# A change to a kernel

A Trainium2 kernel in raw Bass. Each change is traced through the code before it is run; then its result is given, and at the end why.

## The inputs

From the reference program:

~~~python
D_MODEL = 1024
BATCH = 1
SEQ = 512
DEPTH = 2
DEC_BATCH = 8
DEC_SEQ = 1
PAST_LEN = 2048
PAGE_SIZE = 128
MIX_HALF = D_MODEL // 2
SC_WIDTH = MIX_HALF
SC_K = 3
GLA_HEADS = 4
GLA_DV = MIX_HALF // GLA_HEADS
GLA_DK = GLA_DV // 2
GLA_RANK = 16
GLA_TAU = 16.0
GLA_CHUNK = 16
FOX_HEADS = 8
FOX_HD = MIX_HALF // FOX_HEADS
Q_BLOCK = 128
FOX_BIAS_LO = 3.0
FOX_BIAS_HI = 12.0
CF_WIDTH = MIX_HALF
CF_K = 31
D_FF = ((8 * D_MODEL + 3 * 256 - 1) // (3 * 256)) * 256
DN_ALPHA = (2 * DEPTH) ** 0.25
DN_BETA = (8 * DEPTH) ** -0.25
EPS = 1e-5
AB_SPLITS = (SC_WIDTH, SC_WIDTH, SC_WIDTH, GLA_HEADS * GLA_DK, GLA_HEADS * GLA_DK, GLA_HEADS * GLA_DV, GLA_HEADS * GLA_DV, GLA_RANK)
CD_SPLITS = (FOX_HEADS * FOX_HD, FOX_HEADS * FOX_HD, FOX_HEADS * FOX_HD, FOX_HEADS, CF_WIDTH, CF_WIDTH)
F32 = jnp.float32
kernel_name = 'hybrid_conv_gla_fox_conformer_step'
~~~

The reference program's inputs, by name, type and shape:

~~~text
x_prompt: float32 [1, 512, 1024]
x_sample: float32 [8, 1, 1024]
state_conv_a: float32 [8, 2, 512]
state_gla: float32 [8, 4, 64, 128]
cache_k: float32 [160, 128, 8, 64]
cache_v: float32 [160, 128, 8, 64]
cache_logf: float32 [160, 128, 8]
state_conv_d: float32 [8, 30, 512]
page_table: int32 [8, 16]
ab_w_in: float32 [1024, 3088]
ab_conv_w: float32 [3, 512]
gla_w_gate2: float32 [16, 256]
gla_b_gate: float32 [256]
gla_norm_g: float32 [128]
ab_w_out: float32 [1024, 1024]
cd_w_in: float32 [1024, 2568]
fox_b_f: float32 [8]
cf_conv_w: float32 [31, 512]
cf_conv_b: float32 [512]
cf_ln_g: float32 [512]
cf_ln_b: float32 [512]
cd_w_out: float32 [1024, 1024]
ffn_w_in: float32 [2, 1024, 5632]
ffn_w_out: float32 [2, 2816, 1024]
ln_g: float32 [2, 2, 1024]
ln_b: float32 [2, 2, 1024]
~~~

## The kernel

This version passes the check below. Parts that the changes do not touch are left out, as marked.

~~~python
from contextlib import ExitStack
import numpy as np
import concourse.bass as bass
from concourse import mybir
F32 = mybir.dt.float32
F32R = mybir.dt.float32r
BF16 = mybir.dt.bfloat16
I32 = mybir.dt.int32
ALU = mybir.AluOpType
ACT = mybir.ActivationFunctionType
AX = mybir.AxisListType.X
P = 128
D = 1024
KD = D // P
TP = 512
TS = 8
T = TP + TS
HT = T // 2
NB = 8
# ... lines 20 to 27 left out
CENTERED = (3, 4, 0, 5, 1, 6, 2, 7)
NEG = -1e30
GC = TP // P
# ... lines 31 to 35 left out
TILES_AB = 24
TILES_CD = 20
AB_V, AB_Q, AB_K, AB_CG, AB_HV, AB_BG, AB_G = 0, 4, 6, 8, 12, 16, 20
CD_Q, CD_K, CD_V, CD_GATE, CD_A = 0, 4, 8, 12, 16
_PARAMS = [("ln_g", 32), ("ln_b", 32), ("conv_a", 12), ("conv_d", 124), ("cf_b", 4), ("cf_g", 4), ("cf_lb", 4),
           ("b_gate", 2), ("norm_g", 1), ("b_f", 1), ("w_gate2", 256), ("w_r", 128), ("w_f", 320)]
# ... lines 42 to 46 left out
CONST_AT = {"ident": 0, "ones": 128, "later": 256, "scan": 384, "pick": 896, "causal": 904}
CONST_COLS = 904 + 128
IMASK_COLS = LEVELS * 64 + 128
def bass_hybrid_step(nc, A, O):
    with ExitStack() as ctx:
# ... lines 52 to 54 left out
        def sem(name):
            return ctx.enter_context(nc.semaphore(name))
        TB = T * 4
        x = at("x", [P, KD, T], 0)
        o_xs = KD * TB
        xh = at("xh", [P, KD, T], o_xs, F32R)
        xl = at("xl", [P, KD, T], o_xs + KD * TB, F32R)
# ... lines 62 to 78 left out
        table = keep("table", [1, NB * PAGES], I32)
# ... lines 80 to 83 left out
        conv_a_state = keep("conv_a_state", [P, 4, TS, 2])
        tap_t = at("tap_t", [P, 4 - DVE_TILES, TP], small[0])
        o_lf_pages = small[0]
        lf_pages = keep("lf_pages", [P, PAGES, NB, 8])
        qblk = keep("qblk", [P, 4, NB, 2])
# ... lines 89 to 91 left out
        small_c = keep("small_c", [P, 64])
        small_d = keep("small_d", [P, 64])
        tiny = keep("tiny", [P, 16])
# ... lines 95 to 97 left out
        def par_of(name, w):
            return par[:, PARAM_AT[name]:PARAM_AT[name] + w]
        ident = con[:, 0:128]
# ... lines 101 to 110 left out
        pj = at("pj", [P, TILES_AB, T], o_z)
        o_g = o_z + TILES_AB * TB
        attn = at("attn", [P, GC * 4, P], o_g)
        vtok = at("vtok", [P, GC, 512], o_g + 8192)
        gla_o = at("gla_o", [P, 4, T], o_g + 24576)
        gla_s0 = at("gla_s0", [P, NB, 2, P], o_g + 24576 + 8320)
        assert 24576 + 8320 + 8192 + TILES_AB * TB <= zone
        kwtok = at("kwtok", [P, GC, 256], o_xs)
        gla_s = at("gla_s", [P, GC, 2, P], o_xs + 4096)
        gla_kv = at("gla_kv", [P, NB, 2, P], o_z + AB_V * TB)
# ... lines 121 to 128 left out
        vsam = at("vsam", [NB, 512], o_rstd)
# ... lines 130 to 140 left out
        s_all = at("s_all", [P, NB, 8, PAGES + 1], o_k + 32768)
        decay = at("decay", [P, NB, 8, PAGES], o_k + 32768 + 4352)
        ext_d = at("ext_d", [P, 4, TS, 31], o_k + 32768 + 8448)
        prod_d = at("prod_d", [P, 4, TS, 31], o_xs + 8192)
        vtok2 = at("vtok2", [P, GC, 512], o_xs)
# ... lines 146 to 150 left out
        v_st = [at(f"v_st{i}", [P, GC, P], o) for i, o in enumerate((o_xs + 18432, o_gate_t + TB))]
# ... lines 152 to 159 left out
        ps = ctx.enter_context(nc.psum_tensor("ps", [P, 8, 512], F32))
# ... lines 161 to 168 left out
        x_hi = sem("x_hi")
        x_split = sem("x_split")
        acc_free = [sem(f"acc_free{i}") for i in range(2)]
# ... lines 172 to 190 left out
        hid_hi = sem("hid_hi")
        hid_split = sem("hid_split")
        out_sent = sem("out_sent")
        y_sent = sem("y_sent")
        logf_sent = sem("logf_sent")
        r_sum, r_copied, z_sum, z_pre, z_log, log_a = (sem(n) for n in ("r_sum", "r_copied", "z_sum", "z_pre", "z_log", "log_a"))
        v_turned, v_tok = sem("v_turned"), sem("v_tok")
        lv_diff, lv_exp, lv_qk, lv_scores, lv_kept = (sem(n) for n in ("lv_diff", "lv_exp", "lv_qk", "lv_scores", "lv_kept"))
# ... lines 199 to 206 stand in the diff
        f_sum, f_pre, f_log, f_done, later_in, later_sum, decay_ready, rows_used, q_staged, ks_copied, kt_done, p_staged, v_masked = (
            sem(n) for n in ("f_sum", "f_pre", "f_log", "f_done", "later_in", "later_sum", "decay_ready", "rows_used", "q_staged", "ks_copied",
                          "kt_done", "p_staged", "v_masked"))
        fox_staged, s_ready, neg_max, exp_done, p_ready, p_turned, pt_copied, pv_done, o_evac = (
            sem(n) for n in ("fox_staged", "s_ready", "neg_max", "exp_done", "p_ready", "p_turned", "pt_copied", "pv_done", "o_evac"))
        self_in, self_sum = sem("self_in"), sem("self_sum")
        page_in = [sem(f"page_in{i}") for i in range(4)]
        lf_in = sem("lf_in")
# ... lines 215 to 230 left out
        def _(sp):
# ... lines 232 to 246 left out
            sp.dma_start(conv_a_state[:], A["conv_a_state"]).then_inc(state_in, 16)
            sp.dma_start(gla_s0[:], A["gla_state"]).then_inc(state_in, 16)
# ... lines 249 to 253 left out
            with sp.Fori(0, NB) as i:
# ... lines 255 to 262 left out
            with sp.Fori(NB, 11) as i:
# ... lines 264 to 293 left out
            with sp.Fori(1, NB) as b:
# ... lines 295 to 305 left out
        def _(act):
            own = [0]
            def link(ins):
                own[0] += 1
                ins.then_inc(act_own, 1)
                act.wait_ge(act_own, own[0])
            act.wait_ge(par_in, 32)
            nc.scalar.activation(ident_b[:], ident, ACT.Copy)
            nc.scalar.activation(causal_b[:], con[:, 904:1032], ACT.Copy).then_inc(setup, 1)
            act.wait_ge(setup, 2)
            act.sem_inc(exp_done, 2)
            act.sem_inc(pt_copied, 2)
            act.sem_inc(ks_copied, 2)
# ... lines 319 to 322 left out
            def next_rounded(name, i, j, last):
                s = PH[name][0]
                b = BLOCKS.get(name, KD)
                if last and j >= 4 - SPLIT:
# ... lines 327 to 359 left out
            def split_rows(src, k):
                nc.scalar.activation(xh[:, k, :], src, ACT.Copy).then_inc(x_hi, 1)
            def normalise_d():
                g, b = par_of("cf_g", 4), par_of("cf_lb", 4)
# ... lines 364 to 388 left out
            def normalise_x(idx, split):
# ... lines 390 to 393 left out
                for k in range(KD + 1):
# ... lines 395 to 398 left out
                    if k > 0 and split:
                        act.wait_ge(ln_out, base + k)
                        split_rows(x[:, k - 1, :], k - 1)
            def gate_up(name):
                s, _, _, _ = PH[name]
                m0 = 0 if name == "f0_in" else 22
                def tile(i, j):
                    m = i * 2 + j // 2
                    act.wait_ge(slot_used, i * 4 + (SPLIT + s + j + 1))
                    if j % 2 == 0:
# ... lines 409 to 411 left out
                        nc.scalar.sem_inc(acc_free[0], 1)
# ... lines 413 to 419 left out
            for k in range(KD):
                act.wait_ge(x_in, 32)
                split_rows(x[:, k, :], k)
# ... lines 423 to 426 left out
            def linear_attention(i):
                if i == 0:
                    act.wait_ge(z_sum, 1)
                    for t in range(2):
                        last = nc.scalar.activation(halves(zpre[:, t, :]), ps[:, 4 + 2 * t:6 + 2 * t, 0:HT], ACT.Identity,
                                                    bias=par[:, PARAM_AT["b_gate"] + t:PARAM_AT["b_gate"] + t + 1])
                    link(last)
# ... lines 434 to 436 left out
                elif i == 1:
                    act.wait_ge(v_turned, 1)
                    for c in range(GC):
                        last = nc.scalar.activation(vtok[:, c, :], ps[:, 4 + c, :], ACT.Copy)
                    last.then_inc(v_tok, 1)
                    act.wait_ge(log_a, 1)
                    nc.scalar.activation(tiny[:].rearrange("p (a b) -> p a b", a=2), loga[:, :, TP:T], ACT.Exp).then_inc(sam_decay, 1)
                    level_exps(range(4))
                elif i == 2:
                    act.wait_ge(vsam_turned, 1)
                    nc.scalar.activation(vsam[:], ps[0:NB, 7, :], ACT.Copy).then_inc(vsam_copied, 1)
# ... lines 448 to 454 left out
                else:
                    for j in range(2):
                        act.wait_ge(acc_free[j], TILES_AB // 2 + 1)
                    nc.scalar.activation(pj[:, AB_G:AB_G + 4, :], pj[:, AB_G:AB_G + 4, :], ACT.Silu).then_inc(g_silu, 1)
            product("ab_in", behind=linear_attention)
            act.wait_ge(kw_turned, 1)
            for c in range(GC):
                last = nc.scalar.activation(kwtok[:, c, :], ps[:, 4 + c // 2, 256 * (c % 2):256 * (c % 2) + 256], ACT.Copy)
            last.then_inc(kw_tok, 1)
            for c in range(GC):
                act.wait_ge(o_sum, c + 1)
                nc.scalar.activation(gla_o[:, :, P * c:P * c + P].rearrange("p (a c) t -> p c a t", c=2),
                                     ps[:, 2 * (c % 2):2 * (c % 2) + 2, 0:256].rearrange("p c (a t) -> p c a t", a=2),
                                     ACT.Copy).then_inc(o_copied, 1)
            act.wait_ge(sam_o, 1)
            link(nc.scalar.activation(gla_o[:, :, TP:T].rearrange("p (a c) b -> p c a b", c=2),
                                      ps[:, 0:2, 0:2 * TS].rearrange("p c (a b) -> p c a b", a=2), ACT.Copy))
            act.wait_ge(o_copied, GC)
            nc.scalar.activation(rms_sq[:], gla_o[:], ACT.Square).then_inc(rms_squared, 1)
            act.wait_ge(rms_eps, 1)
# ... lines 475 to 484 stand in the diff
            product_and_squares("f0_out", 1)
            normalise_x(1, True)
            def forget_gates():
                act.wait_ge(f_sum, 1)
                link(nc.scalar.activation(halves(frow[0][:]), ps[0:40, 4:6, 0:HT], ACT.Identity,
                                          bias=par[0:40, PARAM_AT["b_f"]:PARAM_AT["b_f"] + 1]))
                link(nc.scalar.activation(frow[1][:], frow[0][:], ACT.Abs))
# ... lines 492 to 502 left out
            for c in range(GC):
                last = nc.scalar.activation(vtok2[:, c, :], ps[:, c, :], ACT.Copy)
            last.then_inc(v_tok, 1)
            act.wait_ge(acc_free[1], PH["cd_in"][2] // 2 + 10 + 1)
            act.wait_ge(acc_free[0], PH["cd_in"][2] // 2 + 10 + 1)
# ... lines 508 to 510 left out
            def exps(i, u):
# ... lines 512 to 515 left out
                nc.scalar.activation(prob[:, u % 2, 0:P * (tt + 1)], ps[:, u % 2, 0:P * (tt + 1)], ACT.Exp,
                                     bias=tiny[:, u % 2:u % 2 + 1], accum_out=tiny[:, 2 + u % 2:3 + u % 2]).then_inc(exp_done, 1)
# ... lines 518 to 524 left out
            def stage(hp, at_):
                i, one = hp
                pair = i * 2 + one
                if at_ == 1:
                    nc.scalar.activation(q_st[one][:], pj2[:, bass.ds(pair, 1), 0:TP].rearrange("p o n -> p (o n)"),
                                         ACT.Copy, scale=64 ** -0.5)
                elif at_ == 0:
                    nc.scalar.activation(k_st[one][:, 0:TP], pj2[:, bass.ds(pair + CD_K, 1), 0:TP].rearrange("p o n -> p (o n)"),
                                         ACT.Copy)
                elif at_ in (2, 3):
                    h2 = at_ - 2
                    nc.scalar.activation(hsel[one][:, h2, :], hrow[:], ACT.Copy, scale=pick[:, bass.ds(pair * 2 + h2, 1)])
# ... lines 537 to 541 left out
            with act.Fori(0, 2) as i:
                act.wait_ge(pv_done, i * 16 + 2)
                for part in range(5):
                    stage((i, 0), part)
# ... lines 546 to 560 left out
            for k in range(KD):
                split_rows(pj2[:, k if k < 4 else CD_GATE + k - 4, :], k)
# ... lines 563 to 569 left out
        def _(pool):
            def rest(n, j, b):
                pool.wait_ge(w_rounded, n + 1)
                nc.gpsimd.tensor_tensor(wl[:, j % SPLIT, 0:b * P], raw[:, j, 0:b * P],
                                        wh[:, j % SPLIT, 0:b * P].bitcast(F32), ALU.subtract).then_inc(w_rest, 1)
            def next_rest(name, i, j, last):
                s = PH[name][0]
                b = BLOCKS.get(name, KD)
                if last and j >= 4 - SPLIT:
# ... lines 579 to 599 left out
            def hidden(name):
                m0 = 0 if name == "f0_in" else 22
                def tile(i, j):
                    if j % 2 == 1:
                        m = i * 2 + j // 2
                        pool.wait_ge(hid_hi, m0 + m + 1)
                        nc.gpsimd.tensor_tensor(hl[:, bass.ds(m, 1), :].rearrange("p o n -> p (o n)"), hid_t[:],
                                                hh[:, bass.ds(m, 1), :].rearrange("p o n -> p (o n)").bitcast(F32),
                                                ALU.subtract).then_inc(hid_split, 1)
                return tile
            def x_rest(lo):
                for k in range(KD):
                    pool.wait_ge(x_hi, lo + k + 1)
                    nc.gpsimd.tensor_tensor(xl[:, k, :], x[:, k, :], xh[:, k, :].bitcast(F32), ALU.subtract).then_inc(x_split, 1)
            nc.gpsimd.memset(zeros[:], 0.0)
            nc.gpsimd.memset(eps_c[:], EPS).then_inc(setup, 1)
            pool.sem_inc(hid_split, 1)
# ... lines 617 to 623 left out
            pool.wait_ge(conv_a_ready, 1)
            pool.dma_start(O["conv_a_p"], pj[:, AB_CG:AB_CG + 4, TP - 2:TP]).then_inc(out_sent, 16)
            pool.dma_start(O["conv_a_s"], conv_a_state[:]).then_inc(out_sent, 16)
            pool.wait_ge(state_c, GC)
            pool.dma_start(O["gla_p"], gla_s[:, GC - 1]).then_inc(out_sent, 16)
            pool.wait_ge(sam_state, 1)
            pool.dma_start(O["gla_s"], gla_s0[:]).then_inc(out_sent, 16)
# ... lines 631 to 636 left out
            pool.wait_ge(acc_free[1], PH["cd_in"][2] // 2 + 10 + 1)
            pool.wait_ge(acc_free[0], PH["cd_in"][2] // 2 + 10 + 1)
# ... lines 639 to 643 left out
            wd = par_of("conv_d", 4 * CF_TAPS).rearrange("p (t j) -> p t j", j=CF_TAPS)
# ... lines 645 to 648 left out
            with pool.Fori(1, CF_TAPS) as j:
                pool.wait_ge(pool_tap, j * POOL_TILES)
                for t in range(DVE_TILES, 4):
                    nc.gpsimd.tensor_tensor(tap_t[:, t - DVE_TILES, :], upad[:, t, bass.ds(j, TP)],
                                            wd[:, t, bass.ds(j, 1)].to_broadcast([P, TP]), ALU.mult).then_inc(tap_product, 1)
                pool.wait_ge(tap_product, j * POOL_TILES)
                for t in range(DVE_TILES, 4):
                    nc.gpsimd.tensor_tensor(pj2[:, CD_GATE + t, 0:TP], pj2[:, CD_GATE + t, 0:TP], tap_t[:, t - DVE_TILES, :],
                                            ALU.add).then_inc(pool_tap, 1)
# ... lines 658 to 665 left out
        def _(pe):
            pe.sem_inc(slot_used, SPLIT)
            pe.sem_inc(p_turned, 2)
            pe.sem_inc(pv_done, 2)
            pe.sem_inc(pages_free, 4)
            pe.sem_inc(pv_all, 1)
# ... lines 672 to 677 left out
            def product(name, split=None, idx=None, behind_first=None, behind_tile=None, behind_body=None):
                s, slots, t, _ = PH[name]
                def body(i, first_slots=False, behind=None):
                    for j in range(4):
                        n = s + i * 4 + j
                        pe.wait_ge(w_rest, n + 1)
                        if name in BLOCKS:
                            par2, tile, first, lastk = j // 2, t // 2 + i, j % 2 == 0, j % 2 == 1
                            if first:
                                pe.wait_ge(acc_free[par2], tile + 1)
# ... lines 688 to 693 left out
                        else:
                            pe.wait_ge(acc_free[j % 2], t // 2 + i * 2 + j // 2 + 1)
                            out = [ps[:, 2 * (j % 2) + h, 0:HT] for h in range(2)]
                            for k in range(KD):
                                if first_slots and j == 0:
                                    pe.wait_ge(x_split, split + k + 1)
                                mm = three(out, j % 2, k, k, xh, xl, k == 0, k == KD - 1)
# ... lines 701 to 767 left out
            def level_scores(l):
# ... lines 769 to 772 left out
                for u in range(GC * 4):
                    h2, hp, c = u % 2, u // 2 % 2, u // 4
                    r0, place = 64 * h2, 2 * c + hp
                    rows = qk[l % 2][r0:r0 + 64, hp, P * c:P * c + P]
                    bank = 4 + 2 * (l % 2) + h2
# ... lines 778 to 781 left out
            def diagonal_scores(part):
                pe.wait_ge(lv_kept, LEVELS - 1 + part)
                for u in range(8):
                    h2, hp, c = u % 2, u // 2 % 2, 2 * part + u // 4
                    r0, place = 64 * h2, 2 * (c % 2) + hp
                    bank = (4 + 2 * ((LEVELS + part) % 2)) + h2
                    mm = nc.tensor.matmul(ps[:, bank, P * place:P * place + P],
                                          pj[r0:r0 + 64, AB_K + hp, P * c:P * c + P],
                                          pj[r0:r0 + 64, AB_Q + hp, P * c:P * c + P], start=True, stop=True)
                mm.then_inc(lv_scores, 1)
            def linear_attention(i):
# ... lines 793 to 800 left out
                elif i == 1:
                    pe.wait_ge(z_log, 1)
                    for j in range(2):
                        pe.wait_ge(acc_free[j], 2 + 1)
                    for c in range(GC):
                        for h in range(4):
                            mm = nc.tensor.transpose(ps[:, 4 + c, P * h:P * h + P], pj[:, AB_V + h, P * c:P * c + P], ident)
                    mm.then_inc(v_turned, 1)
                elif i == 2:
                    pe.wait_ge(v_tok, 1)
                    for h in range(4):
                        mm = nc.tensor.transpose(ps[0:NB, 7, P * h:P * h + P], pj[:, AB_V + h, TP:T], ident)
                    mm.then_inc(vsam_turned, 1)
                    level_scores(0)
                    pe.wait_ge(vsam_copied, 1)
                    level_scores(1)
                elif i <= 4:
                    level_scores(2 * i - 4)
                    level_scores(2 * i - 3)
                else:
                    level_scores(6)
# ... lines 822 to 827 stand in the diff
                for hp in range(2):
# ... lines 829 to 834 stand in the diff
                for hp in range(2):
# ... lines 836 to 841 stand in the diff
                if c >= 2:
                    pe.wait_ge(o_copied, c - 1)
                for h in range(4):
                    r0, hp = 64 * (h % 2), h // 2
                    out = ps[:, 2 * (c % 2) + h % 2, P * hp:P * hp + P]
                    mm = nc.tensor.matmul(out, vtok[:, c, P * h:P * h + P], attn[:, 8 * (h % 2) + 2 * c + hp, :], start=True, stop=c == 0)
                    if c > 0:
# ... lines 849 to 862 stand in the diff
                for h in range(4):
                    r0, hp = 64 * (h % 2), h // 2
                    mm = nc.tensor.matmul(ps[:, h % 2, TS * hp + b:TS * hp + b + 1], gla_s0[r0:r0 + 64, b, hp, :],
                                          pj[r0:r0 + 64, AB_Q + hp, TP + b:TP + b + 1], start=True, stop=True)
            mm.then_inc(sam_o, 1)
            pe.wait_ge(rms_squared, 1)
            for h in range(4):
                for c in range(GC):
                    nc.tensor.matmul(ps[:, 5, GC * h + c:GC * h + c + 1], rms_sq[:, h, P * c:P * c + P], ones[:, 0:1],
                                     start=True, stop=True)
                mm = nc.tensor.matmul(ps[0:TS, 5, 16 + h:17 + h], rms_sq[:, h, TP:T], ones[:, 0:1], start=True, stop=True)
            mm.then_inc(rms_sum, 1)
            pe.wait_ge(rms_root, 1)
            for h in range(4):
                for c in range(GC):
                    at_ = GC * h + c
                    nc.tensor.matmul(ps[:, h, P * c:P * c + P], small_c[:, at_:at_ + 1].to_broadcast([P, P]), ident,
                                     start=True, stop=True)
                mm = nc.tensor.matmul(ps[:, 4, TS * h:TS * h + TS], small_c[0:TS, 16 + h:17 + h].to_broadcast([TS, P]),
                                      ident[0:TS, 0:TS], start=True, stop=True)
            mm.then_inc(rms_cast, 1)
            product("ab_out", split=KD, idx=0)
            sums(0)
            product("f0_in", split=2 * KD)
            product("f0_out", idx=1)
            sums(1)
            def forget_logits():
                for h in range(2):
                    for k in range(KD):
                        a = PARAM_AT["w_f"] + 40 * k
# ... lines 893 to 895 left out
            def turn_scores(b):
                pe.wait_ge(ks_copied, b + 3)
                pe.wait_ge(s_ready_all, b)
                for s in range(4):
                    mm = nc.tensor.transpose(ps[:, 6, P * s:P * s + P], score_rows[:, P * s:P * s + P], ident)
                mm.then_inc(kt_done, 1)
            def key_slots(i, j, first):
# ... lines 903 to 921 left out
                if first and j == 1:
                    pe.wait_ge(later_in, 1)
                    for h in range(2):
# ... lines 925 to 929 left out
                        mm = nc.tensor.matmul(out.rearrange("p (g n) -> p g n", g=8), ones[0:8, :],
                                              small_b[0:8, None, :].to_broadcast([8, 8, 64]), start=False, stop=True)
                    mm.then_inc(later_sum, 1)
            product("cd_in", split=3 * KD, behind_first=forget_logits, behind_tile=key_slots)
            turn_scores(NB - 1)
            pe.wait_ge(acc_free[0], PH["cd_in"][2] // 2 + 10 + 1)
            pe.wait_ge(acc_free[1], PH["cd_in"][2] // 2 + 10 + 1)
            for c in range(GC):
                for h in range(4):
                    mm = nc.tensor.transpose(ps[:, c, P * h:P * h + P], pj2[:, CD_V + h, P * c:P * c + P], ident)
# ... lines 940 to 943 left out
            nc.tensor.transpose(ps[0:64, 5, 0:P], small_a[:], ident).then_inc(m_turned, 1)
# ... lines 945 to 947 left out
            nc.tensor.matmul(ps[:, 7, 0:64], ones, small_c[:], start=True, stop=True).then_inc(l_sum, 1)
            nc.tensor.matmul(ps[:, 6, 64:128], ones[0:1, :], s_all[0:1, :, :, PAGES].rearrange("p b h -> p (b h)"),
                             start=True, stop=True).then_inc(self_cast, 1)
            def scores(i, u):
                one, h2, tt = u // 8, u // 4 % 2, u % 4
                r0, w = 64 * h2, P * (tt + 1)
# ... lines 954 to 958 left out
                nc.tensor.matmul(out, grow[:, P * tt:P * tt + P], hsel[one][:, h2, 0:w], start=False, stop=False)
                nc.tensor.matmul(ps[:, u % 2, P * tt:w], ident_b[:], causal_b[:], start=False, stop=True).then_inc(s_ready, 1)
            def turned(i, u):
# ... lines 962 to 964 left out
                for c in range(u % 4 + 1):
                    mm = nc.tensor.transpose(ps[:, 2 + u % 2, P * c:P * c + P], prob[:, u % 2, P * c:P * c + P], ident)
                mm.then_inc(p_turned, 1)
            def outputs(i, u):
                one, h2, tt = u // 8, u // 4 % 2, u % 4
                r0 = 64 * h2
# ... lines 971 to 1013 left out
        def _(dve):
            own = [0]
            V = nc.vector
            def link(ins):
                own[0] += 1
                ins.then_inc(dve_own, 1)
                dve.wait_ge(dve_own, own[0])
            for free in (acc_free[0], acc_free[1], hid_ready, o_evac):
                dve.sem_inc(free, 1)
            def acc(j):
                return ps[:, 2 * (j % 2):2 * (j % 2) + 2, 0:HT]
            def copy_tile(name, dst, m, j):
                dve.wait_ge(slot_used, m + (SPLIT + PH[name][0] + 1))
                V.tensor_copy(dst[:, bass.ds(m, 1), :].rearrange("p o (h n) -> p (o h) n", h=2), acc(j))\
                    .then_inc(acc_free[j % 2], 1)
# ... lines 1029 to 1032 left out
            def residual_and_center(name, idx):
                s, slots, t, tiles = PH[name]
                j, base = LN_OF[idx], LN_BASE[idx]
                def add_squares(i):
# ... lines 1037 to 1039 left out
                    V.tensor_tensor(gate_t[:], gate_t[:], hid_t[:], ALU.add).then_inc(ln_added, 1)
                done = 0
                for m in range(tiles):
                    dve.wait_ge(slot_used, SPLIT + s + (m + 1) * slots // tiles)
                    V.scalar_tensor_tensor(out=halves(x[:, m, :]), in0=halves(x[:, m, :]), scalar=ALPHA, in1=acc(m),
                                           op0=ALU.mult, op1=ALU.add).then_inc(acc_free[m % 2], 1)
                    if m > 0:
                        dve.wait_ge(acc_free[m % 2], (t + m) // 2 + 2)
                    if m == 1:
                        dve.wait_ge(acc_free[0], t // 2 + 2)
                        link(V.tensor_tensor(rstd[:], x[:, 0, :], x[:, 1, :], ALU.add))
                    elif m == 2:
                        V.tensor_tensor(rstd[:], rstd[:], x[:, 2, :], ALU.add).then_inc(ln_first, 1)
                    elif m == 4:
                        dve.wait_ge(acc_free[1], (t + 3) // 2 + 2)
                        dve.wait_ge(ln_guess, j + 1)
                    if m >= 4:
                        first = done
                        while done < (3, 5, 7, 8)[m - 4]:
                            k = CENTERED[done]
                            V.scalar_tensor_tensor(out=halves(x[:, k, :]), in0=ps[:, 4:6, 0:HT], scalar=-1.0 / (P * GUESS),
                                                   in1=halves(x[:, k, :]), op0=ALU.mult, op1=ALU.add).then_inc(ln_centered, 1)
                            done += 1
                        if m < 7:
                            dve.wait_ge(ln_centered, base + done)
                            if m == 4:
                                link(V.tensor_tensor(rstd[:], x[:, CENTERED[0], :], x[:, CENTERED[1], :], ALU.add))
                                first = 2
                            for i in range(first, done):
                                last = V.tensor_tensor(rstd[:], rstd[:], x[:, CENTERED[i], :], ALU.add)
                                if i == 6:
                                    last.then_inc(ln_part, 1)
                                else:
                                    link(last)
                            for i in range(max(first, 1) if m > 4 else 1, done):
                                add_squares(i)
            def normalise_x(idx):
# ... lines 1077 to 1080 left out
                def center(k):
                    return V.scalar_tensor_tensor(out=halves(x[:, k, :]), in0=ps[:, 6:8, 0:HT], scalar=-1.0 / D,
                                                  in1=halves(x[:, k, :]), op0=ALU.mult, op1=ALU.add)
                center(0)
                dve.wait_ge(ln_var, idx + 1)
                V.scalar_tensor_tensor(out=halves(rstd[:]), in0=ps[:, 4:6, 0:HT], scalar=1.0 / D, in1=halves(rstd[:]),
                                       op0=ALU.mult, op1=ALU.subtract).then_inc(ln_veps, 1)
                for k in range(1, KD):
                    last = center(k)
                dve.wait_ge(ln_std, idx + 1)
                link(last)
# ... lines 1092 to 1094 left out
            def rest_rows(src, lo):
                for k in range(KD):
                    dve.wait_ge(x_hi, lo + k + 1)
                    V.tensor_tensor(xl[:, k, :], src(k), xh[:, k, :].bitcast(F32), ALU.subtract).then_inc(x_split, 1)
            def normalise_d():
# ... lines 1100 to 1103 left out
                for k in range(n):
                    V.scalar_tensor_tensor(out=halves(src(k)), in0=ps[:, 4:6, 0:HT], scalar=-1.0 / (P * n),
                                           in1=halves(src(k)), op0=ALU.mult, op1=ALU.add).then_inc(ln_centered, 1)
# ... lines 1107 to 1115 left out
            def hidden(name):
                s, _, _, _ = PH[name]
                m0 = 0 if name == "f0_in" else 22
                with dve.Fori(0, 22) as m:
# ... lines 1120 to 1124 left out
                    dve.sem_inc(acc_free[1], 1)
# ... lines 1126 to 1128 left out
            rest_rows(x_rows, 0)
            dve.wait_ge(r_sum, 1)
            V.tensor_copy(halves(r_t[:]), ps[0:16, 4:6, 0:HT]).then_inc(r_copied, 1)
            copy_tiles("ab_in", pj, 0, 4)
            dve.wait_ge(par_in, 32)
            dve.wait_ge(z_log, 1)
            link(V.scalar_tensor_tensor(out=loga[:], in0=zpre[:], scalar=0.0, in1=zexp[:], op0=ALU.min, op1=ALU.subtract))
            V.tensor_scalar(loga[:], loga[:], 1.0 / 16.0, None, ALU.mult).then_inc(log_a, 1)
            dve.wait_ge(log_a, 1)
            for t in range(2):
                last = V.tensor_tensor_scan(gcum[:, t, :], scan_on, loga[:, t, 0:TP], 0.0, ALU.mult, ALU.add)
            link(last)
            copy_tiles("ab_in", pj, 4, 8)
            dve.wait_ge(acc_free[0], 4 + 1)
            dve.wait_ge(acc_free[1], 4 + 1)
            link(V.tensor_scalar(pj[:, AB_Q:AB_Q + 2, :], pj[:, AB_Q:AB_Q + 2, :], 64 ** -0.5, None, ALU.mult))
            dve.wait_ge(state_in, 64)
            def level_diff(l):
# ... lines 1147 to 1149 left out
                mid = g[:, :, half - 1:half].to_broadcast([P, 2 * TP // (2 * half), half])
                V.tensor_tensor(d[:, :, half:], g[:, :, half:], mid, ALU.subtract)
                V.tensor_tensor(d[:, :, 0:half], mid, g[:, :, 0:half], ALU.subtract).then_inc(lv_diff, 1)
            def level_qk(l):
# ... lines 1154 to 1157 left out
                q, k = by_block(pj[:, AB_Q:AB_Q + 2, 0:TP]), by_block(pj[:, AB_K:AB_K + 2, 0:TP])
# ... lines 1159 to 1163 left out
            def level_keep(l):
# ... lines 1165 to 1169 left out
                mask = imask[:, None, 64 * l:64 * l + 64].to_broadcast([P, 16, 64]).rearrange("p u (n b) -> p u n b", b=half)
# ... lines 1171 to 1184 left out
            U, Y = AB_CG, AB_HV
            wa = par_of("conv_a", 12).rearrange("p (t j) -> p t j", j=3)
            def conv_a(part):
                if part == 0:
                    link(V.tensor_tensor(pj[:, U:U + 4, :], pj[:, U:U + 4, :], pj[:, Y:Y + 4, :], ALU.mult))
                elif part == 1:
                    for t in range(4):
                        last = V.tensor_scalar(pj[:, Y + t, :], pj[:, U + t, :], wa[:, t, 2:3], None, ALU.mult)
                    link(last)
                else:
                    s = part - 1
                    for t in range(4):
                        V.scalar_tensor_tensor(out=pj[:, Y + t, s:TP], in0=pj[:, U + t, 0:TP - s], scalar=wa[:, t, 2 - s:3 - s],
                                               in1=pj[:, Y + t, s:TP], op0=ALU.mult, op1=ALU.add)
                        last = V.scalar_tensor_tensor(out=pj[:, Y + t, TP:T], in0=conv_a_state[:, t, :, 2 - s],
                                                      scalar=wa[:, t, 2 - s:3 - s], in1=pj[:, Y + t, TP:T],
                                                      op0=ALU.mult, op1=ALU.add)
                    link(last)
            for i in range(2, 6):
                for j in range(4):
                    copy_tile("ab_in", pj, 4 * i + j, j)
                    if i == 5:
                        conv_a(j)
                l = 2 * i - 4
                level_keep(l)
# ... lines 1210 to 1215 stand in the diff
                if i == 2:
                    next_diff(l + 5)
                if i == 4:
                    dve.wait_ge(lv_qk, LEVELS)
                    V.tensor_tensor(gdiff[:, 0].rearrange("p t (n b) -> p (t n) b", b=P),
                                    g4[:, :, P - 1:P].to_broadcast([P, 8, P]), g4, ALU.subtract).then_inc(kw_diff, 1)
            dve.wait_ge(kw_exp, 1)
            V.tensor_tensor(qk[0][:], pj[:, AB_K:AB_K + 2, 0:TP], gdiff[:, 0], ALU.mult)
            V.tensor_tensor(qk[1][:], pj[:, AB_Q:AB_Q + 2, 0:TP], gdiff[:, 1], ALU.mult).then_inc(kw_ready, 1)
            for part in range(2):
                bank = 4 + 2 * ((LEVELS + part) % 2)
                dve.wait_ge(lv_scores, LEVELS + part + 1)
                dve.wait_ge(lv_kept, LEVELS + part)
# ... lines 1229 to 1238 stand in the diff
                    dve.wait_ge(state_c, c)
                for hp in range(2):
                    for h2 in range(2):
                        r = slice(64 * h2, 64 * h2 + 64)
                        src = ps[r, 4 + c, 256 * hp + P * h2:256 * hp + P * h2 + P]
                        if c == 0:
                            last = V.tensor_copy(gla_s[r, 0, hp, :], src)
                        else:
                            last = V.scalar_tensor_tensor(out=gla_s[r, c, hp, :], in0=gla_s[r, c - 1, hp, :],
# ... lines 1248 to 1279 stand in the diff
            residual_and_center("f0_out", 1)
            normalise_x(1)
            dve.wait_ge(lf_in, 16 * PAGES * NB)
            lfp = lf_pages[:].rearrange("p g b h -> p g (b h)")
            V.memset(lf_later[:, PAGES - 1, :], 0.0)
            link(V.tensor_copy(lf_later[:, PAGES - 2, :], lfp[:, PAGES - 1, :]))
            for g in range(PAGES - 3, -1, -1):
                link(V.tensor_tensor(lf_later[:, g, :], lf_later[:, g + 1, :], lfp[:, g + 1, :], ALU.add))
            copy_tiles("cd_in", pj2, 0, 4)
            for j in range(2):
                dve.wait_ge(acc_free[j], PH["cd_in"][2] // 2 + 2 + 1)
            for h2 in range(2):
                r = slice(64 * h2, 64 * h2 + 64)
                last = V.tensor_scalar(qblk[r, :, :, h2], pj2[r, CD_Q:CD_Q + 4, TP:T], 64 ** -0.5, None, ALU.mult)
            link(last)
# ... lines 1295 to 1302 left out
            link(V.tensor_scalar(t4, e, 1.0, None, ALU.add))
            link(V.scalar_tensor_tensor(out=t5, in0=t4, scalar=-1.0, in1=e, op0=ALU.add, op1=ALU.subtract))
            link(V.reciprocal(t4, t4))
            link(V.tensor_tensor(t5, t5, t4, ALU.mult))
            link(V.tensor_tensor(t5, t5, lf, ALU.subtract))
            link(V.scalar_tensor_tensor(out=lf, in0=z, scalar=0.0, in1=t5, op0=ALU.min, op1=ALU.add))
            dve.sem_inc(f_done, 1)
            link(V.tensor_tensor(small_b[0:8, :].rearrange("p (b h) -> p b h", h=8),
                                 lf[0:8, TP:T][:, :, None].to_broadcast([8, NB, 8]),
                                 ident[0:8, None, 0:8].to_broadcast([8, NB, 8]), ALU.mult))
            dve.sem_inc(later_in, 1)
            link(V.memset(t4[:, 0:TP], 1.0))
            V.tensor_tensor_scan(t5[:, 0:TP], t4[:, 0:TP], lf[:, 0:TP], 0.0, ALU.mult, ALU.add).then_inc(f_done, 1)
            def add_decay(b):
                dve.wait_ge(kt_done, b + 1)
                one = bass.ds(b, 1)
                V.tensor_tensor(s_all[:, one, :, 0:PAGES].rearrange("p o h (s g) -> p (o h) s g", s=4),
                                ps[:, 6, :].rearrange("p (s g c) -> p c s g", s=4, g=4)[:, 0:8],
                                decay[:, one].rearrange("p o h (s g) -> p (o h) s g", s=4), ALU.add).then_inc(s_ready_all, 1)
            def tiles_and_keys(i, first=False, last=False):
                for j in range(4):
# ... lines 1324 to 1331 left out
                    if (j == 1 and not first) or (j == 3 and not last):
# ... lines 1333 to 1336 left out
            tiles_and_keys(4, last=True)
            add_decay(NB - 1)
            a0 = PH["cd_in"][2] // 2 + 10 + 1
            dve.wait_ge(acc_free[0], a0)
            dve.wait_ge(acc_free[1], a0)
            V.tensor_tensor(small_a[:].rearrange("p (a b c) -> p a b c", a=4, b=NB), qblk[:],
                            pj2[:, CD_K:CD_K + 4, TP:T][:, :, :, None].to_broadcast([P, 4, NB, 2]), ALU.mult).then_inc(self_in, 1)
# ... lines 1344 to 1351 left out
            V.tensor_copy(s_all[0:1, :, :, PAGES].rearrange("p b (a c) -> p b a c", a=4),
                          ps[0:1, 5, 0:64].rearrange("p (a b c) -> p b a c", a=4, b=NB)).then_inc(s_ready_all, 1)
            dve.wait_ge(s_ready_all, NB + 1)
# ... lines 1355 to 1358 left out
            link(V.tensor_reduce(small_c[0:64, 0:1], ps[0:64, 5, 0:P], AX, ALU.max))
            V.tensor_scalar(small_b[0:64, :], ident[0:64, 0:64], small_c[0:64, 0:1], None, ALU.mult).then_inc(m_diag, 1)
            dve.wait_ge(m_cast, 1)
            V.tensor_tensor(sa, sa, ps[:, 6, 0:64][:, :, None].to_broadcast([P, 64, PAGES + 1]), ALU.subtract).then_inc(s_shifted, 1)
            dve.wait_ge(d_sig, 1)
            U = CD_GATE
            wd = par_of("conv_d", 4 * CF_TAPS).rearrange("p (t j) -> p t j", j=CF_TAPS)
            link(V.tensor_tensor(pj2[:, U:U + 4, :], pj2[:, U:U + 4, :], pj2[:, CD_A:CD_A + 4, :], ALU.mult))
            V.memset(upad[:, :, 0:U_PAD], 0.0)
            link(V.tensor_copy(upad[:, :, U_PAD:U_PAD + TP], pj2[:, U:U + 4, 0:TP]))
            dve.sem_inc(u_ready, 1)
            for t in range(DVE_TILES):
                V.tensor_scalar(pj2[:, U + t, 0:TP], upad[:, t, 0:TP], wd[:, t, 0:1], None, ALU.mult).then_inc(d_tap, 1)
            dve.wait_ge(p_all, 1)
            V.tensor_reduce(small_c[:], sa, AX, ALU.add).then_inc(l_part, 1)
# ... lines 1374 to 1376 left out
            def unit_max(i, u):
                tt = u % 4
                dve.wait_ge(s_ready, i * 16 + (u + 1))
                V.tensor_reduce(tiny[:, u % 2:u % 2 + 1], ps[:, u % 2, 0:P * (tt + 1)], AX, ALU.max, negate=True).then_inc(neg_max, 1)
# ... lines 1381 to 1389 left out
            with dve.Fori(0, 2) as i:
# ... lines 1391 to 1393 left out
                for u in range(16):
                    tt = u % 4
                    dve.wait_ge(exp_done, i * 16 + (u + 3))
                    V.reciprocal(tiny[:, 4 + u % 2:5 + u % 2], tiny[:, 2 + u % 2:3 + u % 2]).then_inc(dve_own, 1)
                    dve.wait_ge(dve_own, i * 16 + (o0 + u + 1))
                    V.tensor_scalar(prob[:, u % 2, 0:P * (tt + 1)], prob[:, u % 2, 0:P * (tt + 1)],
                                    tiny[:, 4 + u % 2:5 + u % 2], None, ALU.mult).then_inc(p_ready, 1)
                    if u < 15:
                        unit_max(i, u + 1)
                    if u > 0:
                        j = i * TAPS + u
                        dve.wait_ge(d_tap, DVE_TILES * u + i * (DVE_TILES * TAPS))
                        for t in range(DVE_TILES):
                            V.scalar_tensor_tensor(out=pj2[:, U + t, 0:TP], in0=upad[:, t, bass.ds(j, TP)],
                                                   scalar=wd[:, t, bass.ds(j, 1)], in1=pj2[:, U + t, 0:TP],
                                                   op0=ALU.mult, op1=ALU.add).then_inc(d_tap, 1)
                    if tt == 3:
# ... lines 1411 to 1413 left out
                        V.tensor_tensor(v_rows[:].rearrange("p (h d) -> p h d", h=8),
                                        ps[:, 5 + 2 * (b % 2), :].rearrange("p (h d) -> p h d", h=8),
                                        pick[:, :, None].to_broadcast([P, 8, 64]), ALU.mult).then_inc(v_masked, 1)
# ... lines 1417 to 1423 left out
            link(V.tensor_copy(ext_d[:, :, :, CF_TAPS - 1], pj2[:, U:U + 4, TP:T]))
            link(V.tensor_tensor(prod_d[:], ext_d[:], wd[:, :, None, :].to_broadcast([P, 4, TS, CF_TAPS]), ALU.mult))
            V.tensor_reduce(pj2[:, U:U + 4, TP:T], prod_d[:], AX, ALU.add).then_inc(d_u, 1)
            dve.wait_ge(self_cast, 1)
            dve.wait_ge(pv_all, NB + 1)
            for h2 in range(2):
                r = slice(64 * h2, 64 * h2 + 64)
                def of(ap):
                    return ap.rearrange("p (b a c) -> p a b c", b=NB, a=4)[:, :, :, h2]
# ... lines 1433 to 1435 left out
                link(V.tensor_tensor(acc_o, acc_o, past, ALU.add))
                last = V.tensor_tensor(pj2[r, CD_Q:CD_Q + 4, TP:T], acc_o, of(small_d[r, :]), ALU.mult)
            last.then_inc(y_cd, 1)
            normalise_d()
            rest_rows(lambda k: pj2[:, k if k < 4 else CD_GATE + k - 4, :], 4 * KD)
# ... lines 1441 to 1452 left out
_OUTS = {
    "y": (P, KD, T), "conv_a_p": (P, 4, 2), "conv_a_s": (P, 4, TS, 2), "gla_p": (P, 2, P), "gla_s": (P, NB, 2, P),
# ... lines 1455 to 1561 left out
~~~

## The check

Each version is built for the chip and then run in the instruction-level simulator with its race detector on. The run must end, and the outputs must be finite and agree with the reference within bounds. A version can fail by a data race, a semaphore race, a deadlock, NaN or inf, wrong values, a read of memory that it has not written, or a refusal by the build. The simulator fills memory that was never written with NaN and refuses most reads of bytes that still belong to an earlier tile.

## Change 1, to the kernel above

~~~diff
--- before.py
+++ after.py
@@ -199,8 +199,8 @@
         attn_zero = sem("attn_zero")
         kw_diff, kw_exp, kw_ready, kw_turned, kw_tok = (sem(n) for n in ("kw_diff", "kw_exp", "kw_ready", "kw_turned", "kw_tok"))
         kv_sum, state_c, o_sum, o_copied = (sem(n) for n in ("kv_sum", "state_c", "o_sum", "o_copied"))
-        sam_decay, vsam_turned, vsam_copied, vb_sum, vb_used, sam_state, sam_o = (
-            sem(n) for n in ("sam_decay", "vsam_turned", "vsam_copied", "vb_sum", "vb_used", "sam_state", "sam_o"))
+        sam_decay, sam_decayed, vsam_turned, vsam_copied, vb_sum, vb_used, sam_state, sam_o = (
+            sem(n) for n in ("sam_decay", "sam_decayed", "vsam_turned", "vsam_copied", "vb_sum", "vb_used", "sam_state", "sam_o"))
         rms_squared, rms_sum, rms_eps, rms_std, rms_root, rms_cast, g_silu, conv_y, y_ab = (
             sem(n) for n in ("rms_squared", "rms_sum", "rms_eps", "rms_std", "rms_root", "rms_cast", "g_silu", "conv_y", "y_ab"))
         conv_a_ready = sem("conv_a_ready")
@@ -475,10 +475,11 @@
             nc.scalar.activation(small_c[:, 0:20], small_c[:, 0:20], ACT.Sqrt).then_inc(rms_std, 1)
             act.wait_ge(out_sent, 16 * OUT_AB)
             act.wait_ge(conv_y, 1)
-            for k in range(KD):
-                if k == 4:
-                    act.wait_ge(y_ab, 1)
-                split_rows(pj[:, AB_HV + k, :] if k < 4 else gla_o[:, k - 4, :], k)
+            for k in range(4):
+                split_rows(pj[:, AB_HV + k, :], k)
+            for h in range(4):
+                act.wait_ge(y_ab, h + 1)
+                split_rows(gla_o[:, h, :], 4 + h)
             product_and_squares("ab_out", 0)
             normalise_x(0, True)
             product("f0_in", gate_up("f0_in"))
@@ -822,6 +823,14 @@
                     for part in range(2):
                         diagonal_scores(part)
             product("ab_in", split=0, behind_body=linear_attention)
+            def sample_values(part):
+                for b in range(4 * part, 4 * part + 4):
+                    mm = nc.tensor.matmul(ps[:, b % 4, :], ident[0:NB, b:b + 1].to_broadcast([NB, P]), vsam[:],
+                                          start=True, stop=True)
+                mm.then_inc(vb_sum, 1)
+            for j in range(2):
+                pe.wait_ge(acc_free[j], TILES_AB // 2 + 1)
+            sample_values(0)
             pe.wait_ge(kw_ready, 1)
             pe.wait_ge(lv_kept, LEVELS + 2)
             for c in range(GC):
@@ -829,6 +838,8 @@
                     mm = nc.tensor.transpose(ps[:, 4 + c // 2, 256 * (c % 2) + P * hp:256 * (c % 2) + P * hp + P],
                                              qk[0][:, hp, P * c:P * c + P], ident)
             mm.then_inc(kw_turned, 1)
+            pe.wait_ge(vb_used, 1)
+            sample_values(1)
             pe.wait_ge(kw_tok, 1)
             pe.wait_ge(v_tok, 1)
             for c in range(GC):
@@ -836,6 +847,7 @@
                     mm = nc.tensor.matmul(ps[:, 4 + c, 256 * hp:256 * hp + 256], kwtok[:, c, P * hp:P * hp + P],
                                           vtok[:, c, 256 * hp:256 * hp + 256], start=True, stop=True)
                 mm.then_inc(kv_sum, 1)
+            pe.wait_ge(vb_used, 2)
             for c in range(GC):
                 if c > 0:
                     pe.wait_ge(state_c, c)
@@ -849,14 +861,6 @@
                         mm = nc.tensor.matmul(out, gla_s[r0:r0 + 64, c - 1, hp, :],
                                               qk[1][r0:r0 + 64, hp, P * c:P * c + P], start=False, stop=True)
                 mm.then_inc(o_sum, 1)
-            pe.wait_ge(state_c, GC)
-            for b in range(NB):
-                if b == 4:
-                    pe.wait_ge(vb_used, 1)
-                mm = nc.tensor.matmul(ps[:, 4 + b % 4, :], ident[0:NB, b:b + 1].to_broadcast([NB, P]), vsam[:],
-                                      start=True, stop=True)
-                if b % 4 == 3:
-                    mm.then_inc(vb_sum, 1)
             pe.wait_ge(sam_state, 1)
             pe.wait_ge(o_copied, GC - 1)
             for b in range(NB):
@@ -1210,6 +1214,11 @@
                 if i < 5:
                     level_qk(l + 2)
                     level_keep(l + 1)
+                if i == 3:
+                    dve.wait_ge(sam_decay, 1)
+                    V.tensor_tensor(gla_s0[:], gla_s0[:],
+                                    tiny[:].rearrange("p (a b) -> p b a", a=2)[:, :, :, None].to_broadcast([P, NB, 2, P]),
+                                    ALU.mult).then_inc(sam_decayed, 1)
                 if i < 4:
                     level_qk(l + 3)
                     next_diff(l + 4)
@@ -1229,10 +1238,14 @@
                 V.copy_predicated(attn[:].rearrange("p (h u) t -> p h u t", h=2)[:, :, 4 * part:4 * part + 4, :],
                                   imask[:, None, None, 64 * LEVELS:64 * LEVELS + P].to_broadcast([P, 2, 4, P]),
                                   ps[:, bank:bank + 2, :].rearrange("p k (u t) -> p k u t", u=4)).then_inc(lv_kept, 1)
-            V.tensor_copy(conv_a_state[:, :, :, 0], conv_a_state[:, :, :, 1])
-            V.tensor_tensor(pj[:, Y:Y + 4, :], pj[:, Y:Y + 4, :], pj[:, AB_BG:AB_BG + 4, :], ALU.mult).then_inc(conv_y, 1)
-            link(V.memset(small_c[:, 0:20], 1.0))
-            V.tensor_copy(conv_a_state[:, :, :, 1], pj[:, U:U + 4, TP:T]).then_inc(conv_a_ready, 1)
+            for b in range(NB):
+                dve.wait_ge(vb_sum, b // 4 + 1)
+                for h2 in range(2):
+                    r = slice(64 * h2, 64 * h2 + 64)
+                    last = V.tensor_tensor(gla_kv[r, b], ps[r, b % 4, :].rearrange("p (a c v) -> p a c v", a=2, c=2)[:, :, h2, :],
+                                           pj[r, AB_K:AB_K + 2, TP + b:TP + b + 1].to_broadcast([64, 2, P]), ALU.mult)
+                if b % 4 == 3:
+                    last.then_inc(vb_used, 1)
             for c in range(GC):
                 dve.wait_ge(kv_sum, c + 1)
                 if c > 0:
@@ -1248,32 +1261,33 @@
                                                           scalar=gdiff[r, 1, hp, P * c + P - 1:P * c + P], in1=src,
                                                           op0=ALU.mult, op1=ALU.add)
                 last.then_inc(state_c, 1)
-            dve.wait_ge(sam_decay, 1)
-            for b in range(NB):
-                dve.wait_ge(vb_sum, b // 4 + 1)
-                for h2 in range(2):
-                    r = slice(64 * h2, 64 * h2 + 64)
-                    last = V.tensor_tensor(gla_kv[r, b], ps[r, 4 + b % 4, :].rearrange("p (a c v) -> p a c v", a=2, c=2)[:, :, h2, :],
-                                           pj[r, AB_K:AB_K + 2, TP + b:TP + b + 1].to_broadcast([64, 2, P]), ALU.mult)
-                if b == 3:
-                    last.then_inc(vb_used, 1)
-            link(last)
-            link(V.tensor_tensor(gla_s0[:], gla_s0[:],
-                                 tiny[:].rearrange("p (a b) -> p b a", a=2)[:, :, :, None].to_broadcast([P, NB, 2, P]), ALU.mult))
-            V.tensor_tensor(gla_s0[:], gla_s0[:], gla_kv[:], ALU.add).then_inc(sam_state, 1)
+            dve.wait_ge(sam_decayed, 1)
+            dve.wait_ge(vb_used, 2)
+            link(V.tensor_tensor(gla_s0[:], gla_s0[:], gla_kv[:], ALU.add))
+            dve.sem_inc(sam_state, 1)
+            V.tensor_copy(conv_a_state[:, :, :, 0], conv_a_state[:, :, :, 1])
+            V.tensor_tensor(pj[:, Y:Y + 4, :], pj[:, Y:Y + 4, :], pj[:, AB_BG:AB_BG + 4, :], ALU.mult).then_inc(conv_y, 1)
+            link(V.memset(small_c[:, 0:20], 1.0))
+            V.tensor_copy(conv_a_state[:, :, :, 1], pj[:, U:U + 4, TP:T]).then_inc(conv_a_ready, 1)
             dve.wait_ge(rms_sum, 1)
             V.tensor_scalar(small_c[:, 0:16], ps[:, 5, 0:16], 1.0 / P, EPS, ALU.mult, ALU.add)
             V.tensor_scalar(small_c[0:TS, 16:20], ps[0:TS, 5, 16:20], 1.0 / P, EPS, ALU.mult, ALU.add).then_inc(rms_eps, 1)
             dve.wait_ge(rms_std, 1)
             V.reciprocal(small_c[:, 0:20], small_c[:, 0:20]).then_inc(rms_root, 1)
+            dve.wait_ge(g_silu, 1)
+            link(V.tensor_tensor(gla_o[:], gla_o[:], pj[:, AB_G:AB_G + 4, :], ALU.mult))
+            for k in range(4):
+                dve.wait_ge(x_hi, KD + k + 1)
+                V.tensor_tensor(xl[:, k, :], pj[:, AB_HV + k, :], xh[:, k, :].bitcast(F32), ALU.subtract).then_inc(x_split, 1)
             dve.wait_ge(rms_cast, 1)
-            V.scalar_tensor_tensor(out=gla_o[:, :, 0:TP], in0=gla_o[:, :, 0:TP], scalar=par_of("norm_g", 1), in1=ps[:, 0:4, :],
-                                   op0=ALU.mult, op1=ALU.mult)
-            link(V.scalar_tensor_tensor(out=gla_o[:, :, TP:T], in0=gla_o[:, :, TP:T], scalar=par_of("norm_g", 1),
-                                        in1=ps[:, 4, 0:4 * TS].rearrange("p (h b) -> p h b", h=4), op0=ALU.mult, op1=ALU.mult))
-            dve.wait_ge(g_silu, 1)
-            V.tensor_tensor(gla_o[:], gla_o[:], pj[:, AB_G:AB_G + 4, :], ALU.mult).then_inc(y_ab, 1)
-            rest_rows(lambda k: pj[:, AB_HV + k, :] if k < 4 else gla_o[:, k - 4, :], KD)
+            V.scalar_tensor_tensor(out=gla_o[:, :, TP:T], in0=gla_o[:, :, TP:T], scalar=par_of("norm_g", 1),
+                                   in1=ps[:, 4, 0:4 * TS].rearrange("p (h b) -> p h b", h=4), op0=ALU.mult, op1=ALU.mult)
+            for h in range(4):
+                V.scalar_tensor_tensor(out=gla_o[:, h, 0:TP], in0=gla_o[:, h, 0:TP], scalar=par_of("norm_g", 1), in1=ps[:, h, :],
+                                       op0=ALU.mult, op1=ALU.mult).then_inc(y_ab, 1)
+            for h in range(4):
+                dve.wait_ge(x_hi, KD + 5 + h)
+                V.tensor_tensor(xl[:, 4 + h, :], gla_o[:, h, :], xh[:, 4 + h, :].bitcast(F32), ALU.subtract).then_inc(x_split, 1)
             residual_and_center("ab_out", 0)
             normalise_x(0)
             hidden("f0_in")
~~~

### Trace

1. Hunks in order.
 - Semaphores: `sam_decayed` is added.
 - ACT: rows 4..7 of the split now wait on `y_ab` one head at a time (`h + 1`) instead of once.
 - PE: `sample_values(part)` writes banks 0..3, placed once before and once after the `kw_turned` transposes. `vb_used, 2` is waited on before the outputs. The old block in banks 4..7 and its `state_c, GC` wait go.
 - DVE, loop i == 3: `gla_s0` is decayed early and increments `sam_decayed`.
 - DVE, after the diagonal scores: `gla_kv` is built from banks 0..3. The conv_a lines move after `sam_state`.
 - DVE tail: the gate multiply moves ahead of `rms_cast`, four `xl` rows are written ahead of `rms_cast`, and the norm is split by head with four `y_ab` increments.

2. Early decay. Are the operands of `V.tensor_tensor(gla_s0[:], gla_s0[:], tiny...)` ready at i == 3? `dve.wait_ge(state_in, 64)` precedes the loop, and the printed `gla_s0` load increments `state_in`. `tiny` is written by ACT in `linear_attention(1)` with `.then_inc(sam_decay, 1)`, and DVE waits for 1. ACT needs only `log_a` there, which DVE gave earlier, so no cycle forms. The result is consumed after `dve.wait_ge(sam_decayed, 1)`. All operands lie in SBUF with [P, NB, 2, P] shapes.

3. `sample_values(0)`. Are banks 0..3 free? PE waits for `acc_free[j]` >= 24 // 2 + 1 = 13 on both: one initial increment plus 12 tile copies each, so every ab_in copy is done. `vsam` was waited on through `vsam_copied` in `linear_attention(2)`. Four matmuls of 512 fp32 fill one bank each, and the last raises `vb_sum` to 1.

4. DVE side of it. b = 0 waits for `vb_sum` 1, reads bank 0; b = 3 reads bank 3 and raises `vb_used` to 1; b = 4 waits for `vb_sum` 2; b = 7 raises `vb_used` to 2. PE part 1 waits for `vb_used` 1 before rewriting banks 0..3. `gla_kv` covers 8192 bytes from `o_z`, within the four V tiles (8320 bytes). Their readers, the V transposes and the `vsam` transposes, precede `vb_sum` on PE. The pairing holds.

5. Is there a cycle between the two? PE: part 0, kw transposes, wait `vb_used` 1. DVE reaches the loop after `lv_kept` of both parts, and before that `kw_ready` was given. PE waits for `kw_ready` and `lv_kept` LEVELS + 2, neither of which needs `vb_sum`. No cycle.

6. The outputs. Chunk 0 writes banks 0 and 1 after `pe.wait_ge(vb_used, 2)`, so DVE has finished with them. The sample outputs write banks 0 and 1 after `sam_state` 1 and `o_copied` 3; chunk 2 was the last in those banks. The dropped `state_c, GC` guarded banks 4..7. `sam_state` comes after the whole state loop in DVE's strict FIFO, so `rms_sum` in bank 5 is still behind the state reads.

7. `sam_state` and the conv lines. `link(...)` waits for the add, then `dve.sem_inc(sam_state, 1)` runs. Pool's order is `conv_a_ready`, `state_c`, `sam_state`; DVE gives all three without needing Pool's outputs. ACT's `conv_y` wait is after the square root's position. `small_c` is set to 1.0 under `link` before `rms_eps` writes. Nothing is lost.

8. Counts in the tail. ACT's `split_rows(..., 4 + h)` brings `x_hi` to 8 + 4 + h + 1 = 13 + h, and DVE waits for `KD + 5 + h` = 13 + h. Through ACT's wait for `y_ab` h + 1, that also covers DVE's own reread of `gla_o[:, h, :]`. The tail columns of `gla_o` are written before head 0 in FIFO order. Multiplying by the gate before the norm changes only the order of factors. ACT's Square read of `gla_o` is behind `rms_sum`.

9. What did `x_split` guard besides `xl`? Formerly all eight increments of this phase came after the norm had read PSUM. Now DVE runs, for k = 0..3, `V.tensor_tensor(xl[:, k, :], ...).then_inc(x_split, 1)` and only afterwards `dve.wait_ge(rms_cast, 1)` and the reads of bank 4 and of `ps[:, h, :]`, h = 0..3. So `x_split` can reach 8 + 4 = 12 with banks 0..3 still unread.

10. PE after `mm.then_inc(rms_cast, 1)` enters `product("ab_out", split=KD, idx=0)` directly. The K of this product is 1024, eight row blocks, which suits the `else` arm; BLOCKS itself is not printed. There, slot j = 0 waits:
 - `pe.wait_ge(w_rest, n + 1)`: weight slots appear to be prepared SPLIT ahead (`if last and j >= 4 - SPLIT`, `slot_used` starting at SPLIT), so this one belongs to ab_in's end; those lines are left out.
 - `acc_free[0]` >= t // 2 + 1. With t = 24 this is 13, already met since step 3.
 - `x_split` >= 8 + 0 + 1 = 9, met by the early rows.
 Then `three(out, ...)` with `out = [ps[:, 0, 0:HT], ps[:, 1, 0:HT]]` and k == 0 as the starting matmul writes banks 0 and 1.

11. Does anything order that write after DVE's norm reads? Both sides start from the same event: DVE is released by `rms_cast`, and PE simply continues past it. DVE first does the bank 4 tail, then bank 0 (512 columns), then bank 1. Meanwhile PE runs k = 0..3 into banks 0 and 1. Only at k = 4 does PE meet `x_split` >= 13, which follows the norm. None of the four heads' `y_ab` increments is seen by PE sooner. The broadcast values in banks 0 and 1 can be overwritten before DVE reads them. The Trainium skill's PSUM page states that a TensorE write with a VectorE read on one bank and quadrant at once is a collision, and that banks must be guarded by semaphore.

12. Could the weight wait hide it? If ab_out's first slot were rounded by ACT only after its `y_ab` rows, `w_rest` would order PE behind the norm. The rounding lines are left out, but the run-ahead shown by SPLIT points to rounding in the previous product. Slot j = 1 targets banks 2 and 3 behind slot 0's k = 4 wait, so it is safe.

13. Weighing: the sample-state move closes at `vb_used` 2 and `sam_decayed`, and the tail's counts agree. The exposed place is banks 0 and 1 between `rms_cast` and the norm reads. The forecast is that the race detector reports PE's first ab_out matmuls against DVE's `ps[:, h, :]` reads. Damaged values would be the consequence, met later. The remaining doubt is the unseen rounding order and the BLOCKS table.

Verdict before the run: it fails with a data race (chance of passing: 9 in 100).

### Result

The version failed with a data race.

~~~text
PsumBankConflict: PSUM bank conflict (core 0): DVE READ(ps) and the earlier PE WRITE(ps) both use PSUM bank 0, partitions 0-31, and nothing orders them: the earlier instruction is PE instruction #1451 and engine DVE is only synchronized with PE instructions through #1444.
Prior Instruction I-5482 :  PE Matmult wait:S[x_split]>=10 out=[dt.float32@ps_set:[[4096, 128], [1, 260]]] in=[dt.float32r@xh_50_set+520:[[4160, 128], [1, 260]], dt.float32r@wh_53_set+128:[[2816, 128], [1, 128]]] start_tensor_calc=False stop_tensor_calc=False tile_size=(128, 128) tile_position=(0, 0) 
Current Instruction I-10200 : DVE TensorScalarPtr out=[dt.float32@gla_o_81_set:[[2080, 128], [1, 512]]] in=[dt.float32@gla_o_81_set:[[2080, 128], [1, 512]], dt.float32@par_55_set+214:[[920, 128], [1, 1]], dt.float32@ps_set:[[4096, 128], [1, 512]]] op0=AluOpType.mult reverse0=False op1=AluOpType.mult reverse1=False apply_transpose=False is_tensor_scalar_addr=False is_scalar_tensor_tensor=True is_tensor_tensor_scan=False negate_second_output=False  update:S[y_ab]++1
~~~

## Trying a fix

Steps 9 to 11 found this. PE #1451, `x_split` >= 10, is `ab_out` row k = 1 into bank 0; DVE's unordered read, updating `y_ab`, is head 0's norm. PE needs heads 0 and 1 read first; slot 0's later `x_split` waits protect banks 2 and 3.

~~~diff
--- before.py
+++ after.py
@@ -886,4 +886,5 @@
                                       ident[0:TS, 0:TS], start=True, stop=True)
             mm.then_inc(rms_cast, 1)
+            pe.wait_ge(y_ab, 2)
             product("ab_out", split=KD, idx=0)
             sums(0)
~~~

`y_ab` reaches 2 only when DVE has finished heads 0 and 1, the readers of banks 0 and 1. Bank 4's tail read is earlier in DVE order. Slot 0 ends behind `x_split` 16, after heads 2 and 3. DVE reaches the norm from `rms_cast`, `g_silu` and `x_hi` 12, none needing `ab_out`, so no cycle appears. `y_ab` has one incrementing engine. The remaining risk is a later fault, such as an address overlap in unprinted lines. Chance of passing: 90 in 100.

The patched version passed the check.

The pass confirms that ordering `ab_out`'s first slot behind the norm of heads 0 and 1 removes the conflict, and that no later fault stops the run; the patched version was not run on a chip. The patch cures the fault. It gives up slot 0's overlap with those two norm reads; the early `xl` rows stay. Posting their `x_split` increments after head 1 would be another place to mend.

## Why change 1 failed

Unless another wait does so, a count that releases a TensorE product must also imply that earlier reads of the banks it lets the product write are done; the Trainium skill's PSUM page asks for a semaphore guard by bank and quadrant. Before the change `rest_rows(..., KD)` came after the norm, so the first `x_split` of this phase gave that guard.

A chip could be harmed, depending on timing (not run): the write may collide with the read, or replace the broadcast before it.

The trace in hindsight. The forecast was right, by the true cause. Steps 9 to 11 decided it.

Step 2 is false in "ACT needs only `log_a` there": that branch first waits for `v_turned`, 1. PE's `v_turned` needs `z_log`, which DVE also waits for before the loop, and `acc_free` 3, which comes from one initial increment plus two copies before the loop, so its conclusion of no cycle stands.

Step 10 took t = 24 and the `else` arm from unprinted lines; the message confirms the `xh` operand and the `x_split` wait, though not t. Step 12 guessed at rounding from `SPLIT`; the result settles that weight preparation did not order PE behind the norm. Step 13's damaged values were not shown, since the check stopped at the conflict. Its view that the sample-state move closes is borne out by the patched version, which keeps that move and passes.

To carry over. When increments of a semaphore that releases a TensorE product are moved ahead of PSUM reads, list the banks that the product can write under the early count, and check that this count or another wait still orders the writes after those reads.
